# A change to a kernel

A Trainium2 kernel in raw Bass. Each change is traced through the code before it is run; then its result is given, and at the end why.

## The inputs

From the reference program:

~~~python
D_MODEL = 1024
BATCH = 1
SEQ = 1024
DEPTH = 1
DEC_BATCH = 8
DEC_SEQ = 8
PAST_LEN = 2048
PAGE_SIZE = 128
ATTN_HEADS = 8
HEAD_DIM = 64
ATTN_WIDTH = ATTN_HEADS * HEAD_DIM
N_KV_HEADS = 2
KV_GROUP = ATTN_HEADS // N_KV_HEADS
IDX_HEADS = 8
IDX_DIM = 64
INDEX_TOPK = 256
ROPE_THETA = 500000.0
Q_BLOCK = 128
CONV_CH = D_MODEL - ATTN_WIDTH
CONV_WIDTH = 31
D_FF = 4 * D_MODEL
RMS_EPS = 1e-6
LN_EPS = 1e-5
IN_SIZES = (ATTN_WIDTH, N_KV_HEADS * HEAD_DIM, N_KV_HEADS * HEAD_DIM,
            IDX_HEADS * IDX_DIM, IDX_DIM, IDX_HEADS, CONV_CH, CONV_CH)
D_IN = sum(IN_SIZES)
kernel_name = 'hymba_conformer_dsa_decoder_step'
_drawn_inputs = setup_inputs
def setup_inputs(seed: int = 0) -> dict:
    key = jax.random.key(seed)
    ks = jax.random.split(key, 24)
    n_pages = PAST_LEN // PAGE_SIZE
    n_used = DEC_BATCH * n_pages
    n_pool = n_used + n_used // 4
    nrm = jax.random.normal
    f32 = jnp.float32
    page_table = jax.random.permutation(ks[0], n_pool)[:n_used].reshape(DEC_BATCH, n_pages).astype(jnp.int32)
    return {
        'x_prompt': nrm(ks[1], (BATCH, SEQ, D_MODEL), f32),
        'x_sample': nrm(ks[2], (DEC_BATCH, DEC_SEQ, D_MODEL), f32),
        'cache_k': nrm(ks[3], (DEPTH, n_pool, PAGE_SIZE, N_KV_HEADS, HEAD_DIM), f32),
        'cache_v': nrm(ks[4], (DEPTH, n_pool, PAGE_SIZE, N_KV_HEADS, HEAD_DIM), f32),
        'cache_idx_k': nrm(ks[5], (DEPTH, n_pool, PAGE_SIZE, IDX_DIM), f32),
        'state_conv': 0.5 * nrm(ks[6], (DEPTH, DEC_BATCH, CONV_WIDTH - 1, CONV_CH), f32),
        'page_table': page_table,
        'norm_mix_pre': 1.0 + 0.05 * nrm(ks[7], (DEPTH, D_MODEL), f32),
        'w_in': nrm(ks[8], (DEPTH, D_MODEL, D_IN), f32) * D_MODEL ** -0.5,
        'conv_dw_w': nrm(ks[9], (DEPTH, CONV_WIDTH, CONV_CH), f32) * CONV_WIDTH ** -0.5,
        'conv_dw_b': 0.02 * nrm(ks[10], (DEPTH, CONV_CH), f32),
        'conv_ln_g': 1.0 + 0.05 * nrm(ks[11], (DEPTH, CONV_CH), f32),
        'conv_ln_b': 0.02 * nrm(ks[12], (DEPTH, CONV_CH), f32),
        'w_out': nrm(ks[13], (DEPTH, ATTN_WIDTH + CONV_CH, D_MODEL), f32) * (ATTN_WIDTH + CONV_CH) ** -0.5,
        'norm_mix_post': 1.0 + 0.05 * nrm(ks[14], (DEPTH, D_MODEL), f32),
        'norm_mlp_pre': 1.0 + 0.05 * nrm(ks[15], (DEPTH, D_MODEL), f32),
        'w_up': nrm(ks[16], (DEPTH, D_MODEL, D_FF), f32) * D_MODEL ** -0.5,
        'w_down': nrm(ks[17], (DEPTH, D_FF, D_MODEL), f32) * D_FF ** -0.5,
        'norm_mlp_post': 1.0 + 0.05 * nrm(ks[18], (DEPTH, D_MODEL), f32),
    }
def setup_inputs(seed=0):
    import zlib
    import numpy as np
    out = dict(_drawn_inputs(seed))
    spreads = {}
    factors = {'conv_ln_b': 3.777}
    for name, (base, spread) in spreads.items():
        noise = np.random.default_rng([zlib.crc32(name.encode()), seed]).standard_normal(out[name].shape)
        drawn = base * np.exp(spread * noise) if base else spread * noise
        out[name] = __import__('jax').numpy.asarray(drawn.astype(out[name].dtype))
    for name, factor in factors.items():
        out[name] = (out[name] * factor).astype(out[name].dtype)
    return out
~~~

## The kernel

This version passes the check below. Parts that the changes do not touch are left out, as marked.

~~~python
from contextlib import ExitStack
import numpy as np
import concourse.bass as bass
from concourse import mybir
F32 = mybir.dt.float32
BF16 = mybir.dt.bfloat16
U32 = mybir.dt.uint32
I32 = mybir.dt.int32
ALU = mybir.AluOpType
ACT = mybir.ActivationFunctionType
AX_X = mybir.AxisListType.X
P = 128
D = 1024
KC = D // P
SEQ = 1024
NB = 8
NT = 8
T = SEQ + NB * NT
RT = SEQ // P + 1
PAST = 2048
PAGE = 128
NPG = PAST // PAGE
RUN = PAST // P
KEYS = PAST + NT
HD = 64
NH = 8
NKV = 2
GRP = NH // NKV
TOPK = 256
CCH = 512
CC = CCH // P
CW = 31
# ... lines 33 to 37 left out
LN_EPS = 1e-5
# ... lines 39 to 46 left out
TCH = ((0, 384), (384, 384), (768, T - 768))
def rows_of(i):
    return P if i < RT - 1 else NB * NT
def key_chunks(n):
    return [(s, min(512, n - s)) for s in range(0, n, 512)]
SEL_BLOCKS = [i for i in range(SEQ // P) if P * (i + 1) > TOPK]
SC_OFF = {}
_o = 0
for _i in SEL_BLOCKS:
    SC_OFF[_i] = _o
    _o += P * (_i + 1)
SC_COLS = _o
# ... lines 59 to 67 stand in the diff
        ps = whole.enter_context(nc.psum_tensor("ps", [P, 8, 512], F32))
        bank = [ps[:, i, :] for i in range(8)]
        def sb_in(stack, name, shape, dt=F32):
            return stack.enter_context(nc.sbuf_tensor(name, shape, dt))
        def sem(name):
            return whole.enter_context(nc.semaphore(name))
        m = {}
        m["identf"] = sb_in(whole, "identf", [P, P])
        m["identb"] = sb_in(whole, "identb", [P, P], BF16)
# ... lines 77 to 81 left out
        with ExitStack() as qkv:
# ... lines 83 to 93 left out
            with ExitStack() as st:
# ... lines 95 to 97 left out
                with ExitStack() as s2:
                    phase_project(nc, s2, sem, sb_in, ps, bank, m, a, out)
                with ExitStack() as s2:
                    phase_select(nc, s2, sem, sb_in, ps, bank, m, a, out)
            with ExitStack() as st:
                phase_attend(nc, st, sem, sb_in, ps, bank, m, a, out)
        with ExitStack() as st:
            phase_out_mlp(nc, st, sem, sb_in, ps, bank, m, a, out)
def phase_project(nc, st, sem, sb_in, ps, bank, m, a, out):
    identf, hT, wring, gvec, neghalf = m["identf"], m["hT"], m["wring"], m["gvec"], m["neghalf"]
    NPAIR = NB // 2
# ... lines 109 to 145 left out
    s_z = sem("p_z")
# ... lines 147 to 156 left out
    s_kt = sem("p_kt")
    s_ke = sem("p_ke")
# ... lines 159 to 163 left out
    s_se = sem("p_se")
# ... lines 165 to 186 left out
    with nc.Block() as block:
# ... lines 188 to 285 left out
            def normalise(i):
                n = rows_of(i)
                act.wait_ge(s_rs, i + 1)
                nc.scalar.activation(x[0:n, i % 2, :], x[0:n, i % 2, :], ACT.Copy,
                                     scale=rstd[0:n, i:i + 1]).then_inc(s_xn, 1)
# ... lines 291 to 303 left out
            def take_pages(e):
                act.wait_ge(s_kt, e + 1)
                pr, q = e // (NPG // 4), e % (NPG // 4)
                nc.scalar.copy(kiS[:, pr, q * 512:(q + 1) * 512], bank[2 + e % 2]).then_inc(s_ke, 1)
# ... lines 308 to 372 left out
                last = nc.tensor.matmul(bank[W_EVENT % 2][:, pr * NH:(pr + 1) * NH], m["rep"][:, pr, :],
                                        wi[0:NB * NT, RT - 1, :], start=True, stop=True)
            last.then_inc(s_tr, 1)
            def turn_pages(e):
                pr, q = e // (NPG // 4), e % (NPG // 4)
                pe.wait_ge(s_br, pr + 1)
                if e >= 2:
                    pe.wait_ge(s_ke, e - 1)
                for j in range(4):
                    last = nc.tensor.transpose(bank[2 + e % 2][:, j * P:(j + 1) * P], braid[:, 4 * q + j, :, :],
                                               identf[:])
                last.then_inc(s_kt, 1)
# ... lines 385 to 414 left out
        def _(dve):
# ... lines 416 to 434 left out
                    last = nc.vector.tensor_copy(m["kT"][:, cols], src[:, 1, :])
# ... lines 436 to 449 left out
            for b2 in range(2):
                for h2 in range(2):
                    src = qiT[h2 * HD:(h2 + 1) * HD, :, SEQ:T].rearrange("p c (r b t) -> p r c b t", b=2, t=NT)
                    dst = bqi[b2 * HD:(b2 + 1) * HD, :, b2, :, :].rearrange("p r (c h) t -> p r c h t", h=2)
                    last = nc.vector.tensor_copy(dst[:, :, :, h2, :], src[:, :, :, b2, :])
                src = kiT[b2 * HD:(b2 + 1) * HD, SEQ:T].rearrange("p (r b t) -> p r b t", b=2, t=NT)
# ... lines 456 to 477 left out
            for c, (s, n) in enumerate(key_chunks(KEYS)):
                dve.wait_ge(s_sw, NPAIR * (c + 1))
                if s < PAST:
                    nc.vector.tensor_copy(scoresS[:, s:s + n], bank[c % 2][0:NB * NT, 0:n]).then_inc(s_se, 1)
                else:
                    nc.vector.tensor_tensor(scoresS[:, s:s + n], bank[c % 2][0:NB * NT, 0:n], limS[:],
                                            ALU.min).then_inc(s_se, 1)
def phase_select(nc, st, sem, sb_in, ps, bank, m, a, out):
    identf, hT, wring, gvec = m["identf"], m["hT"], m["wring"], m["gvec"]
    moT, mask, maskS, scoresS = m["moT"], m["mask"], m["maskS"], m["scoresS"]
# ... lines 488 to 492 left out
    gate = sb_in(st, "gate", [P, 2, 384])
# ... lines 494 to 517 left out
    s_c = sem("s_c")
# ... lines 519 to 528 left out
    s_t = sem("s_t")
# ... lines 530 to 533 left out
    s_z = sem("s_z")
# ... lines 535 to 539 left out
    s_um = sem("s_um")
    s_un = sem("s_un")
    CONSTS = 6
# ... lines 543 to 554 stand in the diff
        def _(sp):
            wr = a["w_rows"].rearrange("(k p) n -> p k n", p=P)
            wu = a["w_u"].rearrange("(k p) n -> p k n", p=P)
            for name, dst in (("bits", bits), ("allones", allones), ("start", start), ("goal", goal),
                              ("causal", causal), ("cs", cs)):
                sp.dma_start(dst[:], a[name]).then_inc(s_c, 16)
# ... lines 561 to 569 left out
            for b in range(NB):
                sp.dma_start(out["conv_s"][b, HIST - NT:HIST, :], tail[b * NT:(b + 1) * NT, 1, :]).then_inc(s_ho, 16)
            sp.wait_ge(s_ho, 16 * (2 + NB))
# ... lines 573 to 578 stand in the diff
                zz = z[0:n, i % 3, :].rearrange("p (h d) -> p h d", d=HD)
                x1, x2 = zz[:, :, 0:HALF], zz[:, :, HALF:ROT]
                cos = cs[0:n, 0, i, :].unsqueeze(1).broadcast_to([n, NH, HALF])
                sin = cs[0:n, 1, i, :].unsqueeze(1).broadcast_to([n, NH, HALF])
# ... lines 583 to 586 left out
                nc.gpsimd.tensor_tensor(t[0], x1, cos, ALU.mult).then_inc(s_ro, 1)
                nc.gpsimd.tensor_tensor(t[1], x2, sin, ALU.mult).then_inc(s_ro, 1)
                nc.gpsimd.tensor_tensor(t[2], x2, cos, ALU.mult).then_inc(s_ro, 1)
                nc.gpsimd.tensor_tensor(t[3], x1, sin, ALU.mult).then_inc(s_ro, 1)
# ... lines 591 to 593 left out
                nc.gpsimd.tensor_tensor(x2, t[2], t[3], ALU.add).then_inc(s_rot, 1)
            for q, (n, c) in enumerate(uunits):
                t0, w = TCH[n]
# ... lines 597 to 609 left out
        def _(act):
# ... lines 611 to 616 left out
            def take_q(i):
                n = rows_of(i)
                act.wait_ge(s_z, i + 1)
                if i >= 3:
                    act.wait_ge(s_tq, i - 2)
                nc.scalar.copy(z[0:n, i % 3, :], bank[2 + i % 6][0:n, 0:QC]).then_inc(s_ze, 1)
            def take_u(q):
                n, c = uunits[q]
                t0, w = TCH[n]
                wp = min(w, SEQ - t0)
                b0 = 2 + 2 * (q % 3)
# ... lines 628 to 635 left out
            for it in range(BITS):
                act.wait_ge(s_cand, it + 1)
                for j in ACT_SETS:
                    n, sc, mk = sets[j]
                    last = nc.scalar.activation(mk, sc, ACT.Sign, bias=cand[0:n, j:j + 1].bitcast(F32),
                                                accum_out=count[0:n, j:j + 1])
# ... lines 642 to 705 left out
        def _(dve):
# ... lines 707 to 718 left out
            def count_all(which, against, op):
                for j in which:
                    n, sc, mk = sets[j]
                    last = nc.vector.tensor_scalar(mk, sc, against[0:n, j:j + 1].bitcast(F32), None, op, ALU.add,
                                                   accum_out=count[0:n, j:j + 1])
# ... lines 724 to 740 left out
                    nc.vector.tensor_scalar(m["qT"][:, :, i * P:i * P + n],
                                            bank[i % 2].rearrange("p (c t) -> p c t", c=4)[:, :, 0:n], SCALE, None,
                                            ALU.mult).then_inc(s_tqe, 1)
# ... lines 744 to 779 left out
            nc.vector.tensor_scalar(need[:], count[:], -1.0, float(TOPK), ALU.mult, ALU.add).then_inc(s_t, 1)
            dve.wait_ge(s_t, 1)
            for j, (n, sc, mk) in enumerate(sets):
# ... lines 783 to 790 left out
                last.then_inc(s_t, 1)
                dve.wait_ge(s_t, 5 * j + 2)
                nc.vector.tensor_tensor_scan(order[0:n, 0:w], tie[0:n, 0:w], tie[0:n, 0:w], 0.0, ALU.add,
                                             ALU.max).then_inc(s_t, 1)
                dve.wait_ge(s_t, 5 * j + 3)
                nc.vector.scalar_tensor_tensor(out=tie[0:n, 0:w], in0=order[0:n, 0:w], scalar=need[0:n, j:j + 1],
                                               in1=tie[0:n, 0:w], op0=ALU.is_le, op1=ALU.mult).then_inc(s_t, 1)
                dve.wait_ge(s_t, 5 * j + 4)
                for s, dst, _ in parts:
                    last = nc.vector.tensor_tensor(dst, dst, shaped(tie, s), ALU.add)
                last.then_inc(s_t, 1)
                dve.wait_ge(s_t, 5 * j + 5)
                nc.vector.tensor_scalar(mk, mk, BIG, -BIG, ALU.mult, ALU.add).then_inc(s_t, 1)
                dve.wait_ge(s_t, 5 * j + 6)
def phase_attend(nc, st, sem, sb_in, ps, bank, m, a, out):
    gvec, neghalf, u, us = m["gvec"], m["neghalf"], m["u"], m["us"]
    conv = m["moT"][:, CC:KC, :]
    identf, identb, moT, mask, maskS = m["identf"], m["identb"], m["moT"], m["mask"], m["maskS"]
    qT, kT, v, repb = m["qT"], m["kT"], m["v"], m["repb"]
    NPAIR = NB // 2
    NBLK = SEQ // P
# ... lines 812 to 816 left out
    kpage = sb_in(st, "kpage", [P, 2, RUN * P])
    vpage = sb_in(st, "vpage", [P, 2, 2, RUN * P])
    kpT = sb_in(st, "kpT", [P, 2, PAST])
    vnew = sb_in(st, "vnew", [NT, NB, P])
    bq = sb_in(st, "bq", [P, NB, NKV, GRP, NT])
    probS = sb_in(st, "probS", [P, KEYS])
    probST = sb_in(st, "probST", [P, NPG + 1, P])
    sm = sb_in(st, "sm", [P, 3, NPAIR])
# ... lines 825 to 847 stand in the diff
    s_at = sem("a_at")
    s_am = sem("a_am")
    s_kt = sem("a_kt")
    s_ke = sem("a_ke")
    s_ss = sem("a_ss")
    s_sm = sem("a_sm")
    s_sp = sem("a_sp")
    s_st = sem("a_st")
    s_se = sem("a_se")
    s_so = sem("a_so")
    s_sn = sem("a_sn")
    s_sa = sem("a_sa")
    s_sx = sem("a_sx")
    s_sf = sem("a_sf")
    s_cv = sem("a_cv")
    s_sum = sem("a_sum")
    s_cen = sem("a_cen")
    s_sq = sem("a_sq")
# ... lines 866 to 871 stand in the diff
    heads = [(i, g, kv) for i in range(NBLK) for g in range(GRP) for kv in range(NKV)]
# ... lines 873 to 879 stand in the diff
            sp.dma_start(dw[:], a["dw"]).then_inc(s_c, 16)
            sp.dma_start(ones[:], a["ones"]).then_inc(s_c, 16)
            for b in range(NB):
                sp.dma_start(vnew[:, b, :], v[b * NT:(b + 1) * NT, RT - 1, :]).then_inc(s_vn, 16)
        @block.gpsimd
        def _(pool):
            def load(cache, dst, b, s):
                pool.indirect_dma_start(out=dst, out_offset=None,
# ... lines 888 to 933 stand in the diff
                if j >= 3:
                    act.wait_ge(s_t, turns_before[j - 2])
                if j % NH == 0 and i >= 2:
                    act.wait_ge(s_ri, i - 1)
                nc.scalar.activation(prob[:, j % 3, 0:n],
                                     ps[:, 2 * (j % 2):2 * (j % 2) + 2, :].rearrange("p b n -> p (b n)")[:, 0:n],
                                     ACT.Exp, bias=mx[:, j % 4:j % 4 + 1],
# ... lines 941 to 962 stand in the diff
                    if q >= 2:
                        act.wait_ge(s_done, q - 1)
                    y = conv[:, c, t0:t0 + w]
# ... lines 966 to 1028 stand in the diff
                    pe.wait_ge(s_p, j - 1)
                for c, (s, n) in enumerate(key_chunks(P * (i + 1))):
                    o = bank[2 * (j % 2) + c][:, 0:n]
                    nc.tensor.matmul(o, identb[:], mask[:, MK_OFF[i] + s:MK_OFF[i] + s + n], start=True, stop=False)
                    last = nc.tensor.matmul(o, qT[kv * HD:(kv + 1) * HD, g, i * P:(i + 1) * P],
                                            kT[kv * HD:(kv + 1) * HD, s:s + n], start=False, stop=True)
                last.then_inc(s_s, 1)
            def turn(j):
                pe.wait_ge(s_p, j + 1)
# ... lines 1038 to 1053 stand in the diff
                for b in range(i + 1):
                    last = nc.tensor.matmul(bank[6 + i % 2][:, h * HD:(h + 1) * HD], probT[:, j % 2, b, :],
                                            v[:, b, kv * HD:(kv + 1) * HD], start=(b == 0), stop=(b == i))
                last.then_inc(s_o, 1)
            def turn_out(i):
                pe.wait_ge(s_ao, i + 1)
                for g in range(GRP):
                    last = nc.tensor.transpose(bank[6 + i % 2][:, g * P:(g + 1) * P],
                                               ao[:, i % 2, g, :, :].rearrange("p k d -> p (k d)"), identf[:])
                last.then_inc(s_at, 1)
            for j in range(len(heads) + 2):
                if j < len(heads):
                    scores(j)
                if 1 <= j <= len(heads):
                    turn(j - 1)
                if j >= 2:
                    values(j - 2)
# ... lines 1071 to 1093 stand in the diff
            def convolve(n):
                for k in range(taps[0], min(taps[0] + n, CC * CW)):
                    c, j = divmod(k, CW)
                    for part, (o, src) in enumerate((
                            (conv[:, c, 0:SEQ], u[:, c, j:j + SEQ]),
                            (conv[:, c, SEQ:T].rearrange("p (b t) -> p b t", t=NT), us[:, c, :, j:j + NT]))):
                        if j == 0:
                            nc.vector.tensor_scalar(o, src, dw[:, c, 0:1], gvec[:, 2 * KC + c:2 * KC + c + 1],
                                                    ALU.mult, ALU.add).then_inc(s_cv, 1)
                        else:
                            dve.wait_ge(s_cv, 2 * k + part - 1)
# ... lines 1105 to 1144 stand in the diff
                dve.wait_ge(s_ri, i + 1)
                dve.wait_ge(s_o, NH * (i + 1))
                if i >= 2:
                    dve.wait_ge(s_at, i - 1)
                nc.vector.tensor_tensor(ao[:, i % 2, :, :, :].rearrange("p g k d -> p (g k) d"),
                                        bank[6 + i % 2].rearrange("p (h d) -> p h d", d=HD),
                                        rinv[:, i % 2, :].unsqueeze(2).broadcast_to([P, NH, HD]),
                                        ALU.mult).then_inc(s_ao, 1)
            def place(i):
# ... lines 1154 to 1159 stand in the diff
                    n = P * (i + 1)
                    dve.wait_ge(s_s, j + 1)
                    if j >= 4:
                        dve.wait_ge(s_p, j - 3)
# ... lines 1164 to 1174 stand in the diff
                    if (j - 2) % NH == 4 and (j - 2) // NH >= 1:
# ... lines 1176 to 1200 stand in the diff
    FG = 4
    NG = FF // P // FG
    NTC = len(TCH)
    xhi = sb_in(st, "xhi", [P, KC, T], F32R)
    xlo = sb_in(st, "xlo", [P, KC, T], F32R)
# ... lines 1206 to 1231 left out
    s_o = sem("o_o")
# ... lines 1233 to 1242 left out
    s_t = sem("o_t")
# ... lines 1244 to 1261 left out
    UPS, DNS = FG * NTC, KC * NTC
    UPG = 2 * FG
    NBK = 6
# ... lines 1265 to 1280 left out
    with nc.Block() as block:
        @block.sync
        def _(sp):
            def load(n, par, src, w):
                if not (isinstance(n, int) and n < 2):
                    sp.wait_ge(s_wlo, n - 1)
                sp.dma_start(wraw[:, par, :].rearrange("p (k n) -> p k n", n=w), src).then_inc(s_raw[par], 16)
# ... lines 1288 to 1576 left out
    rep = np.zeros((NB * NT, NB // 2, P), f)
    for pr in range(NB // 2):
# ... lines 1579 to 1616 left out
    cols = lambda x: x.reshape(-1, P).T
# ... lines 1618 to 1650 left out
~~~

## The check

Each version is built for the chip and then run in the instruction-level simulator with its race detector on. The run must end, and the outputs must be finite and agree with the reference within bounds. A version can fail by a data race, a semaphore race, a deadlock, NaN or inf, wrong values, a read of memory that it has not written, or a refusal by the build. The simulator fills memory that was never written with NaN and refuses most reads of bytes that still belong to an earlier tile.

## Change 1, to the kernel above

~~~diff
--- before.py
+++ after.py
@@ -59,9 +59,8 @@
 MK_OFF = [P * (i * (i + 1) // 2) for i in range(SEQ // P)]
 MK_COLS = P * (SEQ // P) * (SEQ // P + 1) // 2
 ACT_SETS = (2, 5, 6)
-SIDE_PACE = 1.3
-CONV_SAMPLED = 13
-CONV_PROMPT = (0, 0, 1, 1, 1, 2, 2, 2)
+SIDE_PACE = {"q": 1.5, "u": 2.2}
+CONV_PROMPT = (1, 1, 1, 1, 2, 2, 3, 3)
 NSET = len(SEL_BLOCKS) + 1
 def build(nc, a, out):
     with ExitStack() as whole:
@@ -543,12 +542,13 @@
     BITS = 31
     uunits = [(n, c) for n in range(len(TCH)) for c in range(CC)]
     side = [("q", i) for i in range(RT)] + [("u", q) for q in range(len(uunits))]
-    behind = {}
-    for k, unit in enumerate(side):
-        behind.setdefault(min(BITS - 1, int((k + 1) * SIDE_PACE) + 1), []).append(unit)
-    turn_behind = {}
-    for i in range(RT):
-        turn_behind.setdefault(min(BITS - 1, int((i + 1) * SIDE_PACE) + 3), []).append(i)
+    behind, turn_behind, passed = {}, {}, 0.0
+    for unit in side:
+        passed += SIDE_PACE[unit[0]]
+        behind.setdefault(min(BITS - 1, int(passed) + 1), []).append(unit)
+        if unit[0] == "q":
+            late = SIDE_PACE["q"] * RT if unit[1] >= RT - 3 else passed
+            turn_behind.setdefault(min(BITS - 1, int(late) + 3), []).append(unit[1])
     HEV = 2
     with nc.Block() as block:
         @block.sync
@@ -573,6 +573,8 @@
         @block.gpsimd
         def _(pool):
             nc.gpsimd.memset(u[:, :, 0:HIST], 0.0)
+            nc.gpsimd.tensor_copy(m["repb"][:], m["rep"][:])
+            nc.gpsimd.tensor_copy(m["identb"][:], identf[:])
             pool.wait_ge(s_c, 16 * CONSTS)
             for i in range(RT):
                 n = rows_of(i)
@@ -825,23 +827,25 @@
     aoS = sb_in(st, "aoS", [P, 2, P])
     dw = sb_in(st, "dw", [P, CC, CW])
     ones = sb_in(st, "ones", [P, P])
-    prob = vpage[:].rearrange("p s b n -> p (s b n)")[:, 0:3 * SEQ].rearrange("p (s n) -> p s n", s=3)
-    probT = kpage[:].rearrange("p s n -> p (s n)")[:, 0:2 * SEQ].rearrange("p (s b t) -> p s b t", s=2, b=NBLK)
+    lnv = sb_in(st, "lnv", [P, 2, RT])
+    spread = sb_in(st, "spread", [P, 3, P])
+    gate = sb_in(st, "gate_ln", [P, 2, 384])
+    prob = kpT[:].rearrange("p s n -> p (s n)")[:, 0:3 * SEQ].rearrange("p (s n) -> p s n", s=3)
+    probT = probST[:].rearrange("p j t -> p (j t)")[:, 0:2 * SEQ].rearrange("p (s b t) -> p s b t", s=2, b=NBLK)
     sq = u[:, :, 0:384]
-    rs = kpT[:, 0, 0:2 * 384].rearrange("p (s n) -> p s n", s=2)
-    gate = kpT[:, 1, 0:2 * 384].rearrange("p (s n) -> p s n", s=2)
+    ln_wide = bank[4][:, P:P + 384]
+    ln_var = bank[7][:, 2 * P:2 * P + RT]
     s_c = sem("a_c")
     s_vn = sem("a_vn")
     s_z = sem("a_z")
     s_bq = sem("a_bq")
-    s_rb = sem("a_rb")
     s_kp = [sem(f"a_kp{i}") for i in range(2)]
     s_vp = [sem(f"a_vp{i}") for i in range(2)]
     s_s = sem("a_s")
     s_m = sem("a_m")
     s_p = sem("a_p")
     s_t = sem("a_t")
-    s_e = [sem("a_ed"), sem("a_ea")]
+    s_e = sem("a_e")
     s_o = sem("a_o")
     s_ri = sem("a_ri")
     s_ao = sem("a_ao")
@@ -866,6 +870,8 @@
     s_var = sem("a_var")
     s_ve = sem("a_ve")
     s_rs = sem("a_rs")
+    s_dg = sem("a_dg")
+    s_bc = sem("a_bc")
     s_nm = sem("a_nm")
     s_y = sem("a_y")
     s_done = sem("a_done")
@@ -873,7 +879,8 @@
     turns = [(j, b0, min(4, i + 1 - b0)) for j, (i, g, kv) in enumerate(heads) for b0 in range(0, i + 1, 4)]
     turns_before = [len([1 for t in turns if t[0] < j]) for j in range(len(heads) + 1)]
     SP_TURNS = (NPG + 1 + 3) // 4
-    KEV = NB * NPG // 4
+    PT = 2 * NPG // 4
+    ln_tiles = [[i for i in range(RT) if t0 <= i * P < t0 + w] for t0, w in TCH]
     with nc.Block() as block:
         @block.sync
         def _(sp):
@@ -888,46 +895,41 @@
                                         in_=cache.rearrange("a (q r) c -> (a q) (r c)", r=RUN),
                                         in_offset=bass.IndirectOffsetOnAxis(ap=page_row[:, b:b + 1], axis=0)
                                         ).then_inc(s, 16)
+            nc.gpsimd.memset(bq[:], 0.0).then_inc(s_z, 1)
             for b in range(2):
                 load(a["cache_k"], kpage[:, b, :], b, s_kp[b])
-            nc.gpsimd.memset(bq[:], 0.0).then_inc(s_z, 1)
-            nc.gpsimd.tensor_copy(repb[:], m["rep"][:]).then_inc(s_rb, 1)
-            nc.gpsimd.tensor_copy(identb[:], identf[:]).then_inc(s_rb, 1)
             for b in range(4):
                 load(a["cache_v"], vpage[:, b // 2, b % 2, :], b, s_vp[b // 2])
-            for b in range(2, NB):
-                pool.wait_ge(s_kt, NPG // 4 * (b - 1))
-                load(a["cache_k"], kpage[:, b % 2, :], b, s_kp[b % 2])
-                if b >= 4:
-                    pool.wait_ge(s_so, b // 2 - 1)
-                    load(a["cache_v"], vpage[:, b // 2 % 2, b % 2, :], b, s_vp[b // 2 % 2])
-            for n, (t0, w) in enumerate(TCH):
+            def inverse_sigma(n):
                 pool.wait_ge(s_ve, n + 1)
-                nc.gpsimd.tensor_tensor(rs[:, n % 2, 0:w], rs[:, n % 2, 0:w], neghalf[:].broadcast_to([P, w]),
+                tiles = ln_tiles[n]
+                r = rows_of(tiles[-1])
+                if r < P:
+                    nc.gpsimd.tensor_tensor(lnv[0:r, 1, tiles[-1]:tiles[-1] + 1], lnv[0:r, 0, tiles[-1]:tiles[-1] + 1],
+                                            neghalf[0:r, :], ALU.pow)
+                    tiles = tiles[:-1]
+                cols = slice(tiles[0], tiles[-1] + 1)
+                nc.gpsimd.tensor_tensor(lnv[:, 1, cols], lnv[:, 0, cols], neghalf[:].broadcast_to([P, len(tiles)]),
                                         ALU.pow).then_inc(s_rs, 1)
-        def take_turn(eng, copy, e):
-            j, b0, nb = turns[e]
-            eng.wait_ge(s_t, e + 1)
-            if j >= 2:
-                eng.wait_ge(s_o, j - 1)
-            copy(probT[:, j % 2, b0:b0 + nb, :], bank[4 + e % 2].rearrange("p (b t) -> p b t", t=P)[:, 0:nb, :]
-                 ).then_inc(s_e[e % 2], 1)
+            for k in range(NPAIR + 1):
+                if 1 <= k < NPAIR:
+                    inverse_sigma(k - 1)
+                for b in range(2 * k + 2, min(2 * k + 4, NB)):
+                    pool.wait_ge(s_kt, NPG // 4 * (b - 1))
+                    load(a["cache_k"], kpage[:, b % 2, :], b, s_kp[b % 2])
+                for b in range(2 * k + 2, min(2 * k + 4, NB)):
+                    if b >= 4:
+                        pool.wait_ge(s_so, b // 2 - 1)
+                        load(a["cache_v"], vpage[:, b // 2 % 2, b % 2, :], b, s_vp[b // 2 % 2])
         @block.scalar
         def _(act):
-            def take_pages(e):
-                act.wait_ge(s_kt, e + 1)
-                b, q = e // (NPG // 4), e % (NPG // 4)
-                if b >= 2 and q == 0:
-                    act.wait_ge(s_ss, b // 2)
-                nc.scalar.copy(kpT[:, b % 2, q * 512:(q + 1) * 512], bank[6 + e % 2]).then_inc(s_ke, 1)
-            for pr in range(NPAIR):
-                for e in range(2 * NPG // 4 * pr, 2 * NPG // 4 * (pr + 1)):
-                    take_pages(e)
-                act.wait_ge(s_sm, pr + 1)
-                if pr >= 1:
-                    act.wait_ge(s_st, SP_TURNS * pr)
-                nc.scalar.activation(probS[:], ps[:, 0:5, :].rearrange("p b n -> p (b n)")[:, 0:KEYS], ACT.Exp,
-                                     bias=sm[:, 0, pr:pr + 1], accum_out=sm[:, 1, pr:pr + 1]).then_inc(s_sp, 1)
+            def take_turn(e):
+                j, b0, nb = turns[e]
+                act.wait_ge(s_t, e + 1)
+                if j >= 2:
+                    act.wait_ge(s_o, j - 1)
+                nc.scalar.copy(probT[:, j % 2, b0:b0 + nb, :],
+                               bank[4 + e % 2].rearrange("p (b t) -> p b t", t=P)[:, 0:nb, :]).then_inc(s_e, 1)
             for j, (i, g, kv) in enumerate(heads):
                 n = P * (i + 1)
                 act.wait_ge(s_m, j + 1)
@@ -941,22 +943,30 @@
                                      accum_out=rsum[:, i % 2, g * NKV + kv:g * NKV + kv + 1]).then_inc(s_p, 1)
                 if j >= 1:
                     for e in range(turns_before[j - 1], turns_before[j]):
-                        if e % 2 == 1:
-                            take_turn(act, nc.scalar.copy, e)
+                        take_turn(e)
             for e in range(turns_before[len(heads) - 1], len(turns)):
-                if e % 2 == 1:
-                    take_turn(act, nc.scalar.copy, e)
-            for n, (t0, w) in enumerate(TCH):
+                take_turn(e)
+            def take_pages(e):
+                act.wait_ge(s_kt, e + 1)
+                b, q = e // (NPG // 4), e % (NPG // 4)
+                if b >= 2 and q == 0:
+                    act.wait_ge(s_ss, b // 2)
+                nc.scalar.copy(kpT[:, b % 2, q * 512:(q + 1) * 512], bank[5 + e % 2]).then_inc(s_ke, 1)
+            def squares(n):
+                t0, w = TCH[n]
                 act.wait_ge(s_cen, n + 1)
                 if n >= 1:
                     act.wait_ge(s_var, n)
                 nc.scalar.activation(sq[:, :, 0:w], conv[:, :, t0:t0 + w], ACT.Square).then_inc(s_sq, 1)
+            def variance(n):
                 act.wait_ge(s_var, n + 1)
-                if n >= 2:
-                    act.wait_ge(s_nm, n - 1)
-                nc.scalar.activation(rs[:, n % 2, 0:w], bank[2 + n % 2][:, 0:w], ACT.Copy, scale=1.0 / CCH,
-                                     bias=LN_EPS).then_inc(s_ve, 1)
-            for n, (t0, w) in enumerate(TCH):
+                for i in ln_tiles[n]:
+                    r = rows_of(i)
+                    last = nc.scalar.activation(lnv[0:r, 0, i:i + 1], ln_var[0:r, i:i + 1], ACT.Copy,
+                                                scale=1.0 / CCH, bias=LN_EPS)
+                last.then_inc(s_ve, 1)
+            def swish(n):
+                t0, w = TCH[n]
                 act.wait_ge(s_nm, n + 1)
                 for c in range(CC):
                     q = n * CC + c
@@ -966,63 +976,31 @@
                     g, b = gvec[:, 2 * KC + CC + c:2 * KC + CC + c + 1], gvec[:, 2 * KC + 2 * CC + c:2 * KC + 2 * CC + c + 1]
                     nc.scalar.activation(gate[:, q % 2, 0:w], y, ACT.Sigmoid, scale=g, bias=b)
                     nc.scalar.activation(y, y, ACT.Identity, scale=g, bias=b).then_inc(s_y, 1)
+            for e in range(PT):
+                if e == 0:
+                    act.wait_ge(s_t, len(turns))
+                take_pages(e)
+            for k in range(NPAIR + 1):
+                if k + 1 < NPAIR:
+                    for e in range(PT * (k + 1), PT * (k + 1) + 2):
+                        take_pages(e)
+                if k < NPAIR:
+                    act.wait_ge(s_sm, k + 1)
+                    if k >= 1:
+                        act.wait_ge(s_st, SP_TURNS * k)
+                    nc.scalar.activation(probS[:], ps[:, 0:5, :].rearrange("p b n -> p (b n)")[:, 0:KEYS], ACT.Exp,
+                                         bias=sm[:, 0, k:k + 1], accum_out=sm[:, 1, k:k + 1]).then_inc(s_sp, 1)
+                if k + 1 < NPAIR:
+                    for e in range(PT * (k + 1) + 2, PT * (k + 2)):
+                        take_pages(e)
+                if 1 <= k < NPAIR:
+                    squares(k - 1)
+                if k >= 2:
+                    swish(k - 2)
+                if 1 <= k < NPAIR:
+                    variance(k - 1)
         @block.tensor
         def _(pe):
-            pe.wait_ge(s_bq, 2)
-            pe.wait_ge(s_rb, 2)
-            pe.wait_ge(s_vn, 16 * NB)
-            def turn_pages(pr):
-                for e in range(2 * NPG // 4 * pr, 2 * NPG // 4 * (pr + 1)):
-                    b, q = e // (NPG // 4), e % (NPG // 4)
-                    pe.wait_ge(s_kp[b % 2], 16 * (b // 2 + 1))
-                    if e >= 2:
-                        pe.wait_ge(s_ke, e - 1)
-                    if e % (2 * NPG // 4) < 2 and pr >= 1:
-                        pe.wait_ge(s_se, SP_TURNS * pr)
-                        pe.wait_ge(s_sf, 2 * pr)
-                    for j in range(4):
-                        last = nc.tensor.transpose(bank[6 + e % 2][:, j * P:(j + 1) * P],
-                                                   kpage[:, b % 2, (4 * q + j) * P:(4 * q + j + 1) * P],
-                                                   identf[:])
-                    last.then_inc(s_kt, 1)
-            for pr in range(NPAIR):
-                turn_pages(pr)
-                pe.wait_ge(s_ke, 2 * NPG // 4 * (pr + 1))
-                if pr >= 1:
-                    pe.wait_ge(s_sp, pr)
-                for c, (s, n) in enumerate(key_chunks(KEYS)):
-                    nc.tensor.matmul(bank[c][:, 0:n], repb[:, pr, :], maskS[:, s:s + n], start=True, stop=False,
-                                     skip_group_check=True)
-                    for b2 in range(2):
-                        b = 2 * pr + b2
-                        keys = kpT[:, b2, s:s + n] if s < PAST else kT[:, SEQ + b * NT:SEQ + (b + 1) * NT]
-                        last = nc.tensor.matmul(bank[c][b2 * HD:(b2 + 1) * HD, 0:n],
-                                                bq[:, b, :, :, :].rearrange("p k g t -> p (k g t)"), keys,
-                                                start=False, stop=True, skip_group_check=True)
-                last.then_inc(s_ss, 1)
-                pe.wait_ge(s_sp, pr + 1)
-                for q in range(SP_TURNS):
-                    e = SP_TURNS * pr + q
-                    if e >= 2:
-                        pe.wait_ge(s_se, e - 1)
-                    for j in range(4 * q, min(4 * q + 4, NPG + 1)):
-                        w = P if j < NPG else NT
-                        last = nc.tensor.transpose(bank[5 + e % 2][0:w, (j % 4) * P:(j % 4 + 1) * P],
-                                                   probS[:, j * P:j * P + w], identf[:])
-                    last.then_inc(s_st, 1)
-                pe.wait_ge(s_se, SP_TURNS * (pr + 1))
-                pe.wait_ge(s_vp[pr % 2], 16 * 2 * (pr // 2 + 1))
-                for b2 in range(2):
-                    for j in range(NPG + 1):
-                        w = P if j < NPG else NT
-                        vals = vpage[:, pr % 2, b2, j * P:(j + 1) * P] if j < NPG else vnew[:, 2 * pr + b2, :]
-                        last = nc.tensor.matmul(bank[7][b2 * HD:(b2 + 1) * HD, 0:P],
-                                                probST[0:w, j, b2 * HD:(b2 + 1) * HD], vals,
-                                                start=(j == 0), stop=(j == NPG))
-                last.then_inc(s_so, 1)
-                pe.wait_ge(s_sn, pr + 1)
-                nc.tensor.transpose(bank[7][:, P:2 * P], aoS[:, pr % 2, :], identf[:]).then_inc(s_sa, 1)
-            pe.wait_ge(s_sf, 2 * NPAIR)
             def scores(j):
                 i, g, kv = heads[j]
                 if j >= 2:
@@ -1038,16 +1016,14 @@
                 for e in range(turns_before[j], turns_before[j + 1]):
                     _, b0, nb = turns[e]
                     if e >= 2:
-                        pe.wait_ge(s_e[e % 2], e // 2)
+                        pe.wait_ge(s_e, e - 1)
                     for b in range(nb):
                         last = nc.tensor.transpose(bank[4 + e % 2][:, b * P:(b + 1) * P],
                                                    prob[:, j % 3, (b0 + b) * P:(b0 + b + 1) * P], identf[:])
                     last.then_inc(s_t, 1)
             def values(j):
                 i, g, kv = heads[j]
-                for par in range(2):
-                    pe.wait_ge(s_e[par], len([e for e in range(turns_before[j + 1]) if e % 2 == par])) \
-                        if turns_before[j + 1] > par else None
+                pe.wait_ge(s_e, turns_before[j + 1])
                 if j % NH == 0 and i >= 2:
                     pe.wait_ge(s_am, i - 1)
                 h = g * NKV + kv
@@ -1071,23 +1047,103 @@
                     if (j - 2) % NH == 2 and (j - 2) // NH >= 1:
                         turn_out((j - 2) // NH - 1)
             turn_out(NBLK - 1)
-            pe.wait_ge(s_c, 16 * 2)
-            pe.wait_ge(s_cv, 2 * CC * CW)
-            for n, (t0, w) in enumerate(TCH):
-                if n >= 2:
-                    pe.wait_ge(s_cen, n - 1)
+            def turn_pages(pr):
+                for e in range(PT * pr, PT * (pr + 1)):
+                    b, q = e // (NPG // 4), e % (NPG // 4)
+                    pe.wait_ge(s_kp[b % 2], 16 * (b // 2 + 1))
+                    if e >= 2:
+                        pe.wait_ge(s_ke, e - 1)
+                    if e % PT < 2 and pr >= 2:
+                        pe.wait_ge(s_se, SP_TURNS * (pr - 1))
+                    for j in range(4):
+                        last = nc.tensor.transpose(bank[5 + e % 2][:, j * P:(j + 1) * P],
+                                                   kpage[:, b % 2, (4 * q + j) * P:(4 * q + j + 1) * P],
+                                                   identf[:])
+                    last.then_inc(s_kt, 1)
+            def pair_scores(pr):
+                pe.wait_ge(s_ke, PT * (pr + 1))
+                if pr >= 1:
+                    pe.wait_ge(s_sp, pr)
+                for c, (s, n) in enumerate(key_chunks(KEYS)):
+                    nc.tensor.matmul(bank[c][:, 0:n], repb[:, pr, :], maskS[:, s:s + n], start=True, stop=False,
+                                     skip_group_check=True)
+                    for b2 in range(2):
+                        b = 2 * pr + b2
+                        keys = kpT[:, b2, s:s + n] if s < PAST else kT[:, SEQ + b * NT:SEQ + (b + 1) * NT]
+                        last = nc.tensor.matmul(bank[c][b2 * HD:(b2 + 1) * HD, 0:n],
+                                                bq[:, b, :, :, :].rearrange("p k g t -> p (k g t)"), keys,
+                                                start=False, stop=True, skip_group_check=True)
+                last.then_inc(s_ss, 1)
+            def pair_values(pr):
+                pe.wait_ge(s_sp, pr + 1)
+                pe.wait_ge(s_ke, PT * min(pr + 2, NPAIR))
+                for q in range(SP_TURNS):
+                    e = SP_TURNS * pr + q
+                    if e >= 2:
+                        pe.wait_ge(s_se, e - 1)
+                    for j in range(4 * q, min(4 * q + 4, NPG + 1)):
+                        w = P if j < NPG else NT
+                        last = nc.tensor.transpose(bank[5 + e % 2][0:w, (j % 4) * P:(j % 4 + 1) * P],
+                                                   probS[:, j * P:j * P + w], identf[:])
+                    last.then_inc(s_st, 1)
+                pe.wait_ge(s_se, SP_TURNS * (pr + 1))
+                pe.wait_ge(s_vp[pr % 2], 16 * 2 * (pr // 2 + 1))
+                if pr >= 1:
+                    pe.wait_ge(s_sf, 2 * pr)
+                for b2 in range(2):
+                    for j in range(NPG + 1):
+                        w = P if j < NPG else NT
+                        vals = vpage[:, pr % 2, b2, j * P:(j + 1) * P] if j < NPG else vnew[:, 2 * pr + b2, :]
+                        last = nc.tensor.matmul(bank[7][b2 * HD:(b2 + 1) * HD, 0:P],
+                                                probST[0:w, j, b2 * HD:(b2 + 1) * HD], vals,
+                                                start=(j == 0), stop=(j == NPG))
+                last.then_inc(s_so, 1)
+            def channel_sums(n):
+                t0, w = TCH[n]
+                pe.wait_ge(s_cv, 2 * CC * CW)
+                if n >= 1:
+                    pe.wait_ge(s_nm, n)
                 for c in range(CC):
-                    last = nc.tensor.matmul(bank[n % 2][:, 0:w], ones[:], conv[:, c, t0:t0 + w],
+                    last = nc.tensor.matmul(ln_wide[:, 0:w], ones[:], conv[:, c, t0:t0 + w],
                                             start=(c == 0), stop=(c == CC - 1))
                 last.then_inc(s_sum, 1)
-            for n, (t0, w) in enumerate(TCH):
+            def row_squares(n):
                 pe.wait_ge(s_sq, n + 1)
-                if n >= 2:
-                    pe.wait_ge(s_ve, n - 1)
-                for c in range(CC):
-                    last = nc.tensor.matmul(bank[2 + n % 2][:, 0:w], ones[:], sq[:, c, 0:w],
-                                            start=(c == 0), stop=(c == CC - 1))
+                for q, i in enumerate(ln_tiles[n]):
+                    r = rows_of(i)
+                    for c in range(CC):
+                        last = nc.tensor.matmul(ln_var[0:r, i:i + 1], sq[:, c, q * P:q * P + r], ones[:, 0:1],
+                                                start=(c == 0), stop=(c == CC - 1))
                 last.then_inc(s_var, 1)
+            def spread_sigma(n):
+                pe.wait_ge(s_dg, n + 1)
+                for q, i in enumerate(ln_tiles[n]):
+                    r = rows_of(i)
+                    last = nc.tensor.matmul(ln_wide[:, q * P:q * P + r], ones[0:r, :], spread[0:r, q, 0:r],
+                                            start=True, stop=True)
+                last.then_inc(s_bc, 1)
+            pe.wait_ge(s_e, len(turns))
+            pe.wait_ge(s_p, len(heads))
+            pe.wait_ge(s_am, NBLK)
+            pe.wait_ge(s_bq, 2)
+            pe.wait_ge(s_vn, 16 * NB)
+            turn_pages(0)
+            for k in range(NPAIR + 1):
+                if k < NPAIR:
+                    pair_scores(k)
+                if k >= 2:
+                    spread_sigma(k - 2)
+                if 1 <= k < NPAIR:
+                    channel_sums(k - 1)
+                if k + 1 < NPAIR:
+                    turn_pages(k + 1)
+                if k < NPAIR:
+                    pair_values(k)
+                if 1 <= k < NPAIR:
+                    row_squares(k - 1)
+                if k < NPAIR:
+                    pe.wait_ge(s_sn, k + 1)
+                    nc.tensor.transpose(bank[7][:, P:2 * P], aoS[:, k % 2, :], identf[:]).then_inc(s_sa, 1)
         @block.vector
         def _(dve):
             taps = [0]
@@ -1105,40 +1161,6 @@
                             nc.vector.scalar_tensor_tensor(out=o, in0=src, scalar=dw[:, c, j:j + 1], in1=o,
                                                            op0=ALU.mult, op1=ALU.add).then_inc(s_cv, 1)
                     taps[0] = k + 1
-            dve.wait_ge(s_z, 1)
-            for kv in range(NKV):
-                rows = slice(kv * HD, (kv + 1) * HD)
-                nc.vector.tensor_copy(bq[rows, :, kv, :, :].rearrange("p b g t -> p g b t"),
-                                      qT[rows, :, SEQ:T].rearrange("p g (b t) -> p g b t", t=NT)).then_inc(s_bq, 1)
-            dve.wait_ge(s_c, 16 * 2)
-            for pr in range(NPAIR):
-                convolve(CONV_SAMPLED)
-                dve.wait_ge(s_ss, pr + 1)
-                nc.vector.tensor_reduce(sm[:, 0, pr:pr + 1], ps[:, 0:5, :].rearrange("p b n -> p (b n)")[:, 0:KEYS],
-                                        AX_X, ALU.max, negate=True).then_inc(s_sm, 1)
-                for q in range(SP_TURNS):
-                    e = SP_TURNS * pr + q
-                    dve.wait_ge(s_st, e + 1)
-                    if q == 0 and pr >= 1:
-                        dve.wait_ge(s_so, pr)
-                    nj = min(4, NPG + 1 - 4 * q)
-                    w = P if nj > 1 else NT
-                    nc.vector.tensor_copy(probST[0:w, 4 * q:4 * q + nj, :],
-                                          bank[5 + e % 2].rearrange("p (b t) -> p b t", t=P)[0:w, 0:nj, :]
-                                          ).then_inc(s_se, 1)
-                dve.wait_ge(s_sp, pr + 1)
-                nc.vector.reciprocal(sm[:, 2, pr:pr + 1], sm[:, 1, pr:pr + 1]).then_inc(s_sx, 1)
-                dve.wait_ge(s_sx, pr + 1)
-                dve.wait_ge(s_so, pr + 1)
-                nc.vector.tensor_scalar(aoS[:, pr % 2, :], bank[7][:, 0:P], sm[:, 2, pr:pr + 1], None,
-                                        ALU.mult).then_inc(s_sn, 1)
-                dve.wait_ge(s_sa, pr + 1)
-                for kv in range(NKV):
-                    rows = slice(kv * HD, (kv + 1) * HD)
-                    src = bank[7][rows, P:2 * P].rearrange("p (b k g t) -> p b k g t", b=2, k=NKV, g=GRP)
-                    dst = moT[rows, 0:GRP, SEQ + 2 * pr * NT:SEQ + 2 * (pr + 1) * NT].rearrange(
-                        "p g (b t) -> p b g t", b=2)
-                    nc.vector.tensor_copy(dst, src[:, :, kv, :, :]).then_inc(s_sf, 1)
             def finish(i):
                 dve.wait_ge(s_p, NH * (i + 1))
                 nc.vector.reciprocal(rinv[:, i % 2, :], rsum[:, i % 2, :]).then_inc(s_ri, 1)
@@ -1154,6 +1176,7 @@
                 dve.wait_ge(s_at, i + 1)
                 nc.vector.tensor_copy(moT[:, 0:GRP, i * P:(i + 1) * P],
                                       bank[6 + i % 2].rearrange("p (g t) -> p g t", t=P)).then_inc(s_am, 1)
+            dve.wait_ge(s_c, 16 * 2)
             for j in range(len(heads) + 2):
                 if j < len(heads):
                     i, g, kv = heads[j]
@@ -1164,11 +1187,7 @@
                     nc.vector.tensor_reduce(mx[:, j % 4:j % 4 + 1],
                                             ps[:, 2 * (j % 2):2 * (j % 2) + 2, :].rearrange("p b n -> p (b n)")[:, 0:n],
                                             AX_X, ALU.max, negate=True).then_inc(s_m, 1)
-                if 1 <= j <= len(heads):
-                    for e in range(turns_before[j - 1], turns_before[j]):
-                        if e % 2 == 0:
-                            take_turn(dve, nc.vector.tensor_copy, e)
-                    convolve(CONV_PROMPT[heads[j - 1][0]])
+                    convolve(CONV_PROMPT[i])
                 if j >= 2:
                     if (j - 2) % NH == 1 and (j - 2) // NH >= 1:
                         finish((j - 2) // NH - 1)
@@ -1176,25 +1195,83 @@
                         place((j - 2) // NH - 1)
             finish(NBLK - 1)
             place(NBLK - 1)
-            convolve(CC * CW)
-            for n, (t0, w) in enumerate(TCH):
+            dve.wait_ge(s_z, 1)
+            for kv in range(NKV):
+                rows = slice(kv * HD, (kv + 1) * HD)
+                nc.vector.tensor_copy(bq[rows, :, kv, :, :].rearrange("p b g t -> p g b t"),
+                                      qT[rows, :, SEQ:T].rearrange("p g (b t) -> p g b t", t=NT)).then_inc(s_bq, 1)
+            def normalise(n):
+                t0, w = TCH[n]
+                dve.wait_ge(s_bc, n + 1)
+                nc.vector.tensor_tensor(conv[:, :, t0:t0 + w], conv[:, :, t0:t0 + w],
+                                        ln_wide[:, 0:w].unsqueeze(1).broadcast_to([P, CC, w]),
+                                        ALU.mult).then_inc(s_nm, 1)
+            def centre(n):
+                t0, w = TCH[n]
                 dve.wait_ge(s_sum, n + 1)
                 for c in range(CC):
                     y = conv[:, c, t0:t0 + w]
-                    last = nc.vector.scalar_tensor_tensor(out=y, in0=bank[n % 2][:, 0:w], scalar=-1.0 / CCH, in1=y,
+                    last = nc.vector.scalar_tensor_tensor(out=y, in0=ln_wide[:, 0:w], scalar=-1.0 / CCH, in1=y,
                                                           op0=ALU.mult, op1=ALU.add)
                 last.then_inc(s_cen, 1)
-            for n, (t0, w) in enumerate(TCH):
+            def on_diagonal(n):
                 dve.wait_ge(s_rs, n + 1)
-                nc.vector.tensor_tensor(conv[:, :, t0:t0 + w], conv[:, :, t0:t0 + w],
-                                        rs[:, n % 2, 0:w].unsqueeze(1).broadcast_to([P, CC, w]),
-                                        ALU.mult).then_inc(s_nm, 1)
-            for n, (t0, w) in enumerate(TCH):
+                if n >= 1:
+                    dve.wait_ge(s_bc, n)
+                for q, i in enumerate(ln_tiles[n]):
+                    r = rows_of(i)
+                    last = nc.vector.tensor_scalar(spread[0:r, q, 0:r], identf[0:r, 0:r], lnv[0:r, 1, i:i + 1], None,
+                                                   ALU.mult)
+                last.then_inc(s_dg, 1)
+            def swish_product(n):
+                t0, w = TCH[n]
                 for c in range(CC):
                     q = n * CC + c
                     dve.wait_ge(s_y, q + 1)
                     y = conv[:, c, t0:t0 + w]
                     nc.vector.tensor_tensor(y, y, gate[:, q % 2, 0:w], ALU.mult).then_inc(s_done, 1)
+            for k in range(NPAIR + 1):
+                if k < NPAIR:
+                    dve.wait_ge(s_ss, k + 1)
+                    nc.vector.tensor_reduce(sm[:, 0, k:k + 1], ps[:, 0:5, :].rearrange("p b n -> p (b n)")[:, 0:KEYS],
+                                            AX_X, ALU.max, negate=True).then_inc(s_sm, 1)
+                if k == 0:
+                    convolve(CC * CW)
+                if k >= 2:
+                    normalise(k - 2)
+                if 1 <= k < NPAIR:
+                    centre(k - 1)
+                if k < NPAIR:
+                    for q in range(SP_TURNS):
+                        e = SP_TURNS * k + q
+                        dve.wait_ge(s_st, e + 1)
+                        if q == 0 and k >= 1:
+                            dve.wait_ge(s_so, k)
+                        if e == 0:
+                            dve.wait_ge(s_o, len(heads))
+                        nj = min(4, NPG + 1 - 4 * q)
+                        w = P if nj > 1 else NT
+                        nc.vector.tensor_copy(probST[0:w, 4 * q:4 * q + nj, :],
+                                              bank[5 + e % 2].rearrange("p (b t) -> p b t", t=P)[0:w, 0:nj, :]
+                                              ).then_inc(s_se, 1)
+                if k >= 2:
+                    swish_product(k - 2)
+                if k < NPAIR:
+                    dve.wait_ge(s_sp, k + 1)
+                    nc.vector.reciprocal(sm[:, 2, k:k + 1], sm[:, 1, k:k + 1]).then_inc(s_sx, 1)
+                    dve.wait_ge(s_sx, k + 1)
+                    dve.wait_ge(s_so, k + 1)
+                    nc.vector.tensor_scalar(aoS[:, k % 2, :], bank[7][:, 0:P], sm[:, 2, k:k + 1], None,
+                                            ALU.mult).then_inc(s_sn, 1)
+                    dve.wait_ge(s_sa, k + 1)
+                    for kv in range(NKV):
+                        rows = slice(kv * HD, (kv + 1) * HD)
+                        src = bank[7][rows, P:2 * P].rearrange("p (b k g t) -> p b k g t", b=2, k=NKV, g=GRP)
+                        dst = moT[rows, 0:GRP, SEQ + 2 * k * NT:SEQ + 2 * (k + 1) * NT].rearrange(
+                            "p g (b t) -> p b g t", b=2)
+                        nc.vector.tensor_copy(dst, src[:, :, kv, :, :]).then_inc(s_sf, 1)
+                if 1 <= k < NPAIR:
+                    on_diagonal(k - 1)
 def phase_out_mlp(nc, st, sem, sb_in, ps, bank, m, a, out):
     identf, moT, gvec, neghalf = m["identf"], m["moT"], m["gvec"], m["neghalf"]
     F32R = mybir.dt.float32r
~~~

### Trace

1. The diff, hunk by hunk.
- Constants: `SIDE_PACE` becomes a dict, `CONV_PROMPT` changes, `CONV_SAMPLED` goes.
- phase_select: `behind` and `turn_behind` are rebuilt, and Pool copies `repb` and `identb` there.
- phase_attend buffers: new `lnv`, `spread` and `gate_ln`. `prob` moves to `kpT`, `probT` to `probST`. `ln_wide` is bank 4 columns 128:512 and `ln_var` is bank 7 columns 256:265.
- Semaphores: `s_rb` goes, `s_e` becomes one, `s_dg` and `s_bc` are new.
- Pool: K and V loads are mixed with `inverse_sigma`.
- ACT: all prompt turns, then page copies, Exp, squares, variance and swish.
- PE: prompt first, then a `k` loop over pairs and layer norm.
- DVE: the same reordering.

2. Aliases. `prob` needs 3*1024 = 3072 columns and `kpT` has 4096. `probT` needs 2048 and `probST` has 17*128 = 2176. The first page copy overwrites `prob` only after `act.wait_ge(s_t, len(turns))`, when every transpose has read it. The first `probST` copy waits `s_o` for all heads. `sq` overlays `u`: `squares(0)` waits `s_cen`, behind `s_sum`, behind PE's wait for `s_cv` of 2*4*31 = 248. Both aliases are closed.

3. `identb` and `repb` are now written in phase_select and read in phase_attend's Block. Their sources `identf` and `rep` are already used by PE in phase_project. The old in-phase waits `s_rb` go with the old copies, and the phase boundary stands between the new copies and their readers. New SBUF is 72 + 1536 + 3072 = 4680 bytes per partition. The other allocations are partly left out, so no total can be formed.

4. Prompt turns. `s_e` now counts every turn from ACT only. Turn e waits `s_e >= e - 1`, which frees bank 4+e%2. `values(j)` waits `turns_before[j + 1]`. ACT takes the turns of j-1 after Exp j, while PE issues `scores(j)` before `turn(j-1)`. The score wait is `s_p >= j-1`, so this moves. Before the pairs start, PE waits for all of `s_e`, `s_p` and `s_am`, so banks 0 to 7 are clear.

5. Pair loop, first trip. PT = 2*16//4 = 8 and NPG//4 = 4. `turn_pages(0)` covers e = 0..7, pages b = 0 and 1, both loaded at the start. `pair_scores(0)` waits `s_ke` 8 and raises `s_ss` to 1. `turn_pages(1)` covers e = 8..15, b = 2 and 3. Pool's k = 0 trip has `range(2, 4)`: b = 2 waits `s_kt` 4 and b = 3 waits `s_kt` 8, both met by `turn_pages(0)`. ACT takes e = 8 and 9, then waits `s_sm` 1, does the Exp, then takes 10..15. `pair_values(0)` waits `s_sp` 1 and `s_ke` 16, both reached. DVE's convolution ends alone, then its copies, reciprocal and `s_sn` follow. The first trip completes.

6. Second trip, k = 1, PE order: `pair_scores(1)`, `channel_sums(0)`, `turn_pages(2)`, `pair_values(1)`, `row_squares(0)`. `channel_sums(0)` needs `s_cv` 248, already met. `turn_pages(2)` covers e = 16..23. At e = 16, b = 16//4 = 4, and `pe.wait_ge(s_kp[b % 2], 16 * (b // 2 + 1))` asks `s_kp[0] >= 48`. The first three increments of `s_kp[0]` are the loads of b = 0, 2 and 4, so the third load must have landed.

7. Who issues the load of b = 4? Pool's k = 1 trip has `range(4, 6)`, but first comes `if 1 <= k < NPAIR: inverse_sigma(k - 1)`, whose first line is `pool.wait_ge(s_ve, n + 1)`, that is `s_ve >= 1`. Could an earlier increment meet it? `s_ve` is raised only in ACT's `variance`, and `variance(0)` is called at the end of ACT's k = 1 trip, after `act.wait_ge(s_var, 1)`. `s_var` is raised only in `row_squares`, which PE first reaches after `turn_pages(2)`.

8. The chain closes on itself: PE at `turn_pages(2)` waits for page 4. Pool waits for `s_ve` 1 before issuing page 4. ACT's `variance(0)` waits for `s_var` 1, which PE raises later in its own stream. ACT is stopped even earlier, since its k = 1 trip begins with `take_pages(16)`, which waits `s_kt` 17, and PE has raised only 16. No initial load covers b = 4: the start loads K for b in `range(2)` only. The wait does not depend on timing.

9. Shared banks. `channel_sums(0)` writes bank 4 columns 128:512 right after `pair_scores(1)`, while DVE's `tensor_reduce` for k = 1 reads bank 4 columns 0:8 on `s_ss` 2. Nothing orders the two. The bytes are disjoint, but the Trainium skill's PSUM page says TensorE against VectorE on one bank and quadrant collides even at disjoint columns. That access pair comes before the stop of step 6. Whether the detector judges by bytes or by bank decides if it speaks first. Bank 7 has the same shape in trip 1: `row_squares(0)` beside DVE's read of columns 0:128. It lies behind the stop.

10. Layer-norm operands. `ln_tiles` are 3, 3 and 3 tiles; the last has 64 rows and width 256+64 = 320. `inverse_sigma(2)` handles rows 0:64 apart from the full tiles, so no unwritten `lnv` row is read. `spread[0:r, q, 0:r]` matches the matmul's rows. Pool touches only SBUF here. These hold.

11. Weighing. The cycle among PE, Pool and ACT in the k = 1 trip is certain on every schedule. The bank 4 sharing is a real hazard that could be reported earlier if banks are compared, which keeps a share for B. The forecast is a hang: Pool waits for a variance that PE cannot produce before Pool's own load of page 4.

Verdict before the run: it deadlocks (chance of passing: 3 in 100).

### Result

The version failed with a data race.

~~~text
PsumBankConflict: PSUM bank conflict (core 0): DVE READ(ps) and the earlier PE WRITE(ps) both use PSUM bank 4, partitions 0-31, and nothing orders them: the earlier instruction is PE instruction #1724 and engine DVE is only synchronized with PE instructions through #1720.
Prior Instruction I-5247 :  PE Matmult out=[dt.float32@ps_set+2176:[[4096, 128], [1, 384]]] in=[dt.float32@moT_set+7616:[[8704, 128], [1, 384]], dt.float32@ones_set:[[128, 128], [1, 128]]] start_tensor_calc=False stop_tensor_calc=True tile_size=(128, 128) tile_position=(0, 0)  update:S[a_sum]++1
Current Instruction I-6400 : DVE TensorReduce wait:S[a_ss]>=2 out=[dt.float32@sm_set+1:[[12, 128], [1, 1]]] in=[dt.float32@ps_set:[[4096, 128], [1, 2056]]] op=AluOpType.max axis=AxisListType.X negate=True  update:S[a_sm]++1
~~~

## Trying a fix

Step 9 found it: `a_sum` I-5247 writes bank 4 while I-6400 reduces on `a_ss` 2. `ln_wide` writes must follow `s_sp` k + 1, after `turn_pages`, whose pages ACT's Exp needs. Bank 7 needs `s_sf`; steps 7 and 8's cycle needs loads before `inverse_sigma`.

~~~diff
--- before.py
+++ after.py
@@ -913,6 +913,4 @@
                                         ALU.pow).then_inc(s_rs, 1)
             for k in range(NPAIR + 1):
-                if 1 <= k < NPAIR:
-                    inverse_sigma(k - 1)
                 for b in range(2 * k + 2, min(2 * k + 4, NB)):
                     pool.wait_ge(s_kt, NPG // 4 * (b - 1))
@@ -922,4 +920,6 @@
                         pool.wait_ge(s_so, b // 2 - 1)
                         load(a["cache_v"], vpage[:, b // 2 % 2, b % 2, :], b, s_vp[b // 2 % 2])
+                if 1 <= k < NPAIR:
+                    inverse_sigma(k - 1)
         @block.scalar
         def _(act):
@@ -1132,17 +1132,19 @@
                 if k < NPAIR:
                     pair_scores(k)
+                if k + 1 < NPAIR:
+                    turn_pages(k + 1)
+                if k < NPAIR:
+                    pe.wait_ge(s_sp, k + 1)
                 if k >= 2:
                     spread_sigma(k - 2)
                 if 1 <= k < NPAIR:
                     channel_sums(k - 1)
-                if k + 1 < NPAIR:
-                    turn_pages(k + 1)
                 if k < NPAIR:
                     pair_values(k)
-                if 1 <= k < NPAIR:
-                    row_squares(k - 1)
-                if k < NPAIR:
                     pe.wait_ge(s_sn, k + 1)
                     nc.tensor.transpose(bank[7][:, P:2 * P], aoS[:, k % 2, :], identf[:]).then_inc(s_sa, 1)
+                if 1 <= k < NPAIR:
+                    pe.wait_ge(s_sf, 2 * (k + 1))
+                    row_squares(k - 1)
         @block.vector
         def _(dve):
~~~

`s_sp` k + 1 follows both the DVE reduction and the Exp, so bank 4 is free before `ln_wide` is written. `s_sf` clears bank 7 for `row_squares`; the next `pair_values` follows `variance` through `s_rs` and `s_dg`. Page loads of trip k need only PE's trip k - 1. The main risk is a fault in the layer-norm code not yet reached, such as the short last tile; a pass is likely. Chance of passing: 82 in 100.

The patched version passed the check.

The pass bears out bank 4, and the patched version was not run on a chip. The patch cures the fault. The bank 7 and load-order hunks were not tested alone, so no run proves them. It gives up running `channel_sums` and `spread_sigma` beside the reduce and Exp, and `row_squares` beside the `aoS` step. `row_squares` could also stand between `pe.wait_ge(s_sn, k + 1)` and the transpose of `aoS`, with a wait on `s_ve` before that transpose.

## Why change 1 failed

The deciding rule, in the message and on the Trainium skill's PSUM page, is bank × quadrant: disjoint columns do not help.

In the earlier passing kernel the sums ran in banks 0 and 1 after `pe.wait_ge(s_cv, 2 * CC * CW)`, a count that DVE completed after its last prompt reduce.

A chip has the hazard too: overlapping accesses raise `PSUM_COLLISION` and can return wrong reads. Whether they overlap was not run there.

The trace in hindsight. Step 9 held the exact pair, and step 11 ranked it second. Step 9 left open "Whether the detector judges by bytes or by bank", although the skill page it cited states bank × quadrant. PE issues `channel_sums(0)` before `turn_pages(2)`, and DVE reaches its second reduce before the stop too. The two are unordered on every schedule, so the race had to be ranked first.

The cycle of steps 6 to 8 recounts correctly from the code, but the failing run ended before it. The patched version does not have it, since each trip's loads now stand before `inverse_sigma(k - 1)`. The bank 7 overlap of step 9 is also a real one by the same rule. In the patched version `row_squares` stands behind `pe.wait_ge(s_sn, k + 1)`, which orders it after that read of columns 0:128, and `pe.wait_ge(s_sf, 2 * (k + 1))` orders it after DVE's copies out of columns 128:256.

To carry over. When a change places a new accumulator in free columns of a PSUM bank, check every other engine's read or write of that bank in the same 32-partition quadrants for an ordering, regardless of columns. An unordered pair met before a deadlock's stop should be ranked before it.
